# A change to a kernel

A Trainium2 kernel in raw Bass. Each change is traced through the code before it is run; then its result is given, and at the end why.

## The inputs

From the reference program:

~~~python
D_MODEL = 1024
BATCH = 1
SEQ = 1024
DEPTH = 1
D_MIX = D_MODEL
D_POOL = D_MIX // 2
POOL_WINDOWS = (2, 4, 8, 16)
N_POOL_GROUPS = len(POOL_WINDOWS)
POOL_GROUP = D_POOL // N_POOL_GROUPS
HEAD_DIM = 64
D_ATTN = D_MIX - D_POOL
N_HEADS = D_ATTN // HEAD_DIM
N_KV_HEADS = 2
GQA_GROUP = N_HEADS // N_KV_HEADS
D_KV = N_KV_HEADS * HEAD_DIM
WINDOW = 128
BLOCK = 128
IN_WIDTHS = (D_POOL, D_POOL, D_ATTN, D_KV, D_KV, D_ATTN)
D_IN = sum(IN_WIDTHS)
EPS = 1e-6
NEG_INF = -1e30
CHUNK = 64
Q_BLOCK = 128
H_FOX = 8
H_CHK = 8
W_FOX = H_FOX * HEAD_DIM
W_CHK = H_CHK * HEAD_DIM
LEFT_CHUNKS = 8
MAX_REL = 128
N_REL = 2 * MAX_REL + 1
N_BRANCH = 2
D_FF = 4 * D_MODEL
NEG = -1e30
N_IN = 3 * W_FOX + H_FOX + 3 * W_CHK + N_BRANCH * D_MODEL
SPLITS = tuple(np.cumsum([W_FOX, W_FOX, W_FOX, H_FOX, W_CHK, W_CHK, W_CHK]).tolist())
_drawn_inputs = setup_inputs
def setup_inputs(seed=0):
    out = dict(first_inputs(seed))
    for name, value in second_inputs(seed + 1).items():
        if name != "x":
            out[name + "_2"] = value
    return out
def setup_inputs(seed=0):
    import zlib
    import numpy as np
    out = dict(_drawn_inputs(seed))
    spreads = {}
    factors = {'attn_sinks': 5.432,
     'norm1_2': 8.0,
     'rel_bias_2': 3.264,
     'norm2_2': 3.597,
     'final_norm_2': 2.673}
    for name, (base, spread) in spreads.items():
        noise = np.random.default_rng([zlib.crc32(name.encode()), seed]).standard_normal(out[name].shape)
        drawn = base * np.exp(spread * noise) if base else spread * noise
        out[name] = __import__('jax').numpy.asarray(drawn.astype(out[name].dtype))
    for name, factor in factors.items():
        out[name] = (out[name] * factor).astype(out[name].dtype)
    return out
~~~

## The kernel

This version passes the check below. Parts that the changes do not touch are left out, as marked.

~~~python
from contextlib import ExitStack
import concourse.bass as bass
from concourse import mybir
ALU = mybir.AluOpType
ACT = mybir.ActivationFunctionType
F32 = mybir.dt.float32
F32R = mybir.dt.float32r
BF16 = mybir.dt.bfloat16
P = 128
S = 1024
D = 1024
NB = S // P
KT = D // P
HALF = 512
HD = 64
NH = 8
EPS = 1e-6
BIG = 1e30
BAND = 5 * P
REL = BAND + P - 1
POOL_WINDOWS = (2, 4, 8, 16)
PAD = 16
G_POOL = 0
G_K1, G_V1 = 8, 9
G_SWA = 10
G_OUT1 = 18
G_FORGET = 26
G_HEADS2 = 27
G_GATES2 = 51
G_OUT2 = 75
G_MLP = 83
G_END = 147
C_POOL, C_PGATE, C_Q, C_K, C_V, C_AGATE = 0, 512, 1024, 1536, 1664, 1792
C_QA, C_KA, C_VA, C_F, C_QC, C_KC, C_VC, C_GA, C_GB = 0, 512, 1024, 1536, 1544, 2056, 2568, 3080, 4104
CONST_LOADS = 9
CONSTS_MADE = 14
SWA, CHK, FOX = 0, 1, 2
KEY_BLOCKS = {SWA: 2, FOX: 8, CHK: 5}
PAIRS = 4
FILL = {SWA: (1, 1, 1, 1, 1, 1, 1, 1, 1, 1, 1, 1, 1, 0, 1, 0, 1, 1),
        CHK: (2, 2, 2, 2, 2, 2, 2, 2, 1, 1, 1, 0, 0, 1, 0, 1, 1, 2),
        FOX: (2, 2, 2, 2, 2, 2, 2, 2, 1, 1, 1, 1, 0, 0, 0, 1, 1, 2)}
def chunk_ends(kind):
    ends, total = [], 0
    for n, steps in enumerate(FILL[kind]):
        total += steps
        if steps and total % KT == 0:
            ends.append(n)
    return ends
ENDS = {k: chunk_ends(k) for k in FILL}
def keys_of(kind, qb):
    n = min(qb + 1, KEY_BLOCKS[kind])
    return qb + 1 - n, n
def units_of(kind):
    out, first = [], 0
    for qb in range(NB):
        for hh in range(2):
            k0, n = keys_of(kind, qb)
            groups = [(k0 + a, min(4, n - a)) for a in range(0, n, 4)]
            out.append((qb, hh, groups, first))
            first += len(groups)
    return out, first
def score_parts(nk):
    if nk == 1:
        return [2 * P]
    if nk == 5:
        return [3 * P, 2 * P]
    return [min(4, nk - a) * P for a in range(0, nk, 4)]
def score_at(nk):
    parts = score_parts(nk)
    return HALF - parts[0] if len(parts) == 2 else 0
UNITS = {k: units_of(k)[0] for k in (SWA, FOX, CHK)}
GROUPS = {k: units_of(k)[1] for k in (SWA, FOX, CHK)}
GROUP0 = {SWA: 0, CHK: PAIRS * GROUPS[SWA], FOX: PAIRS * (GROUPS[SWA] + GROUPS[CHK])}
class Count:
    def __init__(self, eng, sem):
        self.eng, self.sem, self.at, self.n = eng, sem, 0, 0
    def done(self, ins):
        ins.then_inc(self.sem, 1)
        self.n += 1
    def wait(self):
        self.eng.wait_ge(self.sem, self.at + self.n)
    def loop(self, times, per, body):
        start = self.at + self.n
        with self.eng.Fori(0, times) as i:
            self.at, self.n = start + i * per, 0
            body(i)
            assert self.n == per, (self.n, per)
        self.at, self.n = start + times * per, 0
def build(nc, x, w_in, pool_w, pool_scale, attn_sinks, w_out, norm_pre, norm_post, norm1_2, w_in_2,
          forget_bias_2, rel_tail, w_branch_a_2, w_branch_b_2, w_out_2, norm2_2, w_up_2, w_down_2,
          final_norm_2, out):
    c_rows = nc.dram_tensor("c_rows", (NH, S), F32, kind="Internal").ap()
    rel_rows = nc.dram_tensor("rel_rows", (NH, 768), F32, kind="Internal").ap()
    rel_copies = nc.dram_tensor("rel_copies", (NH, P * REL), F32, kind="Internal").ap()
    x1_store = nc.dram_tensor("x1_store", (P, KT, S), F32, kind="Internal").ap()
    base = (nc.sbuf_base + 31) // 32 * 32
    KB = 1024
    used = {"top": base}
    def place(name, shape, dtype, offset):
        return nc.alloc_sbuf_tensor_at(name, shape, dtype, offset=offset)
    def keep(name, shape, dtype):
        size = 4 if dtype in (F32, F32R) else 2
        for n in shape[1:]:
            size *= n
        t = place(name, shape, dtype, used["top"])
        used["top"] += (size + 31) // 32 * 32
        return t
# ... lines 109 to 135 left out
    X = place("X", [P, KT, S], F32, X0)
    O0 = X0 + 32 * KB
    O = place("O", [P, KT, S], F32, O0)
    T0 = O0 + 32 * KB
    def t_at(name, shape, dtype, kib):
        return place(name, shape, dtype, T0 + kib * KB)
# ... lines 142 to 152 left out
    tmp = t_at("tmp", [P, S], F32, 0)
# ... lines 154 to 169 left out
    BUF = {SWA: dict(q=[q_st[0], q_swa1], kh=[k_hi[0]] * 2, kl=[k_lo[0]] * 2, v=[v_seq[0]] * 2,
# ... lines 171 to 190 left out
    def f32(ap):
        return ap.bitcast(F32)
    with ExitStack() as ctx:
        ps = ctx.enter_context(nc.psum_tensor("ps", [P, 8, HALF], F32))
        def pair(n):
            return ps[:, 2 * n:2 * n + 2, :].rearrange("p b n -> p (b n)")
        def bank(n, cols=HALF):
            return ps[:, n, 0:cols]
        def sem(name):
            return ctx.enter_context(nc.semaphore(name))
# ... lines 201 to 208 left out
        pairs_free = sem("pairs_free")
# ... lines 210 to 220 left out
        rstd_ready = sem("rstd_ready")
# ... lines 222 to 237 left out
        turned_copied = sem("turned_copied")
# ... lines 239 to 275 left out
        def _(sp):
            def load(before, slot, src):
                if before is not None:
                    sp.wait_ge(weights_split, before - 1)
                    sp.sem_inc(slots_begun)
                sp.dma_start(raw[:, slot], src).then_inc(raw_loaded[slot], 16)
            def chunk(g, w, col, w_second=None, first=False):
                if not isinstance(col, int):
                    col = sp.snap(col)
                for half in range(2):
                    if w_second is None:
                        src = w[:, 4 * half:4 * half + 4, bass.ds(col, P)]
                    else:
                        src = (w, w_second)[half][:, :, bass.ds(col, P)]
                    load(None if first else 2 * g + half, half, src)
# ... lines 291 to 332 left out
        def _(pool):
# ... lines 334 to 351 left out
            made.wait()
            pool.affine_select(out=outside[:], in_=outside[:], compare_op=ALU.is_ge, fill=BIG,
                               base=-1, pattern=[[1, 256]], channel_multiplier=-1).then_inc(consts_made, 1)
            for h in range(NH):
                pool.memset(slopes[:, h:h + 1], 2.0 ** -(h + 1)).then_inc(consts_made, 1)
            pool.memset(mean_w[:], 1.0 / D).then_inc(consts_made, 1)
            pool.memset(ones[:], 1.0).then_inc(consts_made, 1)
            def chunk(g, first=False):
                for half in range(2):
                    pool.wait_ge(raw_loaded[half], 16 * (g + 1))
                    if not first:
                        pool.wait_ge(halves_done, 2 * g + half - 1)
                    pool.tensor_tensor(w_hi[:, half].rearrange("p k n -> p (k n)"),
                                       raw[:, half].rearrange("p k n -> p (k n)"),
                                       ones[:, 0:1].broadcast_to([P, 4 * P]), ALU.mult).then_inc(hi_made, 1)
                    pool.wait_ge(hi_made, 2 * g + half + 1)
                    pool.tensor_tensor(w_lo[:, half], raw[:, half], f32(w_hi[:, half]),
                                       ALU.subtract).then_inc(weights_split, 1)
            def chunks(g0, g1):
                with pool.Fori(g0, g1) as g:
                    chunk(g)
# ... lines 373 to 380 left out
        def _(pe):
            def k_step(g, k, to, dist_, hi=h_hi, lo=h_lo, ready=None, split=None, order=None):
                half, kk = k // 4, k % 4
                if order is None:
                    order, slot = 2 * g + half, half
                else:
                    slot = order % 2
                if k == 0:
                    pe.wait_ge(pairs_free, g + 3 - dist_)
                if kk == 0:
                    pe.wait_ge(weights_split, order + 1)
                if ready is not None:
                    pe.wait_ge(ready[0], ready[1] + k)
                dst = to if split is None or half == 0 else split
                first = k == 0 or (split is not None and kk == 0)
                last = k == KT - 1 or (split is not None and kk == 3)
                w1, w2 = w_hi[:, slot, kk], w_lo[:, slot, kk]
                for n in range(2):
                    c = slice(n * HALF, (n + 1) * HALF)
                    o = bank(2 * dst + n)
                    pe.matmul(o, w1, hi[:, k, c], start=first, stop=False)
                    pe.matmul(o, w1, lo[:, k, c], start=False, stop=False)
                    mm = pe.matmul(o, w2, hi[:, k, c], start=False, stop=last)
                if kk == 3:
                    mm.then_inc(halves_done, 1)
            def chunk(g, to, dist_=2, **operand):
                for k in range(KT):
                    k_step(g, k, to, dist_, **operand)
            def mean_square(n):
                pe.wait_ge(summed, KT * (n + 1))
                for b in range(NB):
                    mm = pe.matmul(ps[:, 6, b:b + 1], sumsq[:, b * P:(b + 1) * P], mean_w[:],
                                   start=True, stop=True)
                mm.then_inc(mean_done, 1)
            def spread_rms(n):
                pe.wait_ge(diag_made, n + 1)
                for b in range(2):
                    mm = pe.matmul(bank(6 + b), ones[:], diag[:, b * HALF:(b + 1) * HALF],
                                   start=True, stop=True)
                mm.then_inc(spread_done, 1)
            def turn_v(g_v, pair_no, group0):
                pe.wait_ge(pairs_free, g_v + 3)
                pe.wait_ge(turned_copied, 1 + group0)
                for b in range(NB):
                    mm = pe.transpose(ps[:, 6 + b // 4, (b % 4) * P:(b % 4 + 1) * P],
                                      tmp[:, b * P:(b + 1) * P], ident[:])
                mm.then_inc(v_turned, 1)
            def turn_heads(pair_no, qb):
                pe.wait_ge(o_scaled, 1 + 16 * pair_no + 2 * qb + 2)
                pe.wait_ge(heads_stored, 1 + pair_no * NB + qb)
                pe.transpose(bank(3, P), o_seq[:, qb % 2], ident[:]).then_inc(heads_turned, 1)
            def attention(kind, pair_no, group0, st, kv=None, g_v=None, v_no=None, g_next=None, fill=3):
                buf, units = BUF[kind], UNITS[kind]
                u0 = pair_no * 16
                steps = [(g_next + c, k) for c in range(fill) for k in range(KT)] if fill else []
                at = 0
                def scores(n):
                    qb, hh, _, _ = units[n]
                    head = hh if kv is None else kv
                    k0, nk = keys_of(kind, qb)
                    pe.wait_ge(masked, 1 + u0 + n)
                    lhs = buf["q"][st][:, hh, qb * P:(qb + 1) * P]
                    key, parts, start = k0 * P, score_parts(nk), score_at(nk)
                    for i, w in enumerate(parts):
                        cols = slice(key, key + w)
                        o = ps[:, 4 + i, start:start + w]
                        pe.matmul(o, lhs, buf["kh"][st][:, head, cols], start=True, stop=False)
                        if kind == FOX and i == len(parts) - 1:
                            diagonal = nk * P - P - (key - k0 * P) + start
                            pe.matmul(ps[:, 4 + i, diagonal:diagonal + P], ident_b[:], causal_b[:],
                                      start=False, stop=False, skip_group_check=True)
                        mm = pe.matmul(o, lhs, buf["kl"][st][:, head, cols], start=False, stop=True)
                        key, start = key + w, 0
                    mm.then_inc(scored, 1)
                def turn(n):
                    _, _, groups, g = units[n]
                    k0 = groups[0][0]
                    pe.wait_ge(probs_ready, u0 + n + 1)
                    for gi, (kb, cnt) in enumerate(groups):
                        pe.wait_ge(turned_copied, 1 + group0 + max(g + gi - 1, 0))
                        for b in range(cnt):
                            at_ = (kb - k0 + b) * P
                            mm = pe.transpose(ps[:, 6 + (g + gi) % 2, b * P:(b + 1) * P],
                                              buf["probs"][:, n % 2, at_:at_ + P], ident[:])
                        mm.then_inc(turned, 1)
                def weigh(n):
                    _, hh, groups, g = units[n]
                    head = hh if kv is None else kv
                    pe.wait_ge(o_scaled, 1 + u0 + n)
                    for gi, (kb, cnt) in enumerate(groups):
                        pe.wait_ge(turned_copied, 1 + group0 + (g + gi + 1))
                        for b in range(cnt):
                            mm = pe.matmul(bank(2, HD), buf["probs_t"][:, (g + gi) % 4, b * P:(b + 1) * P],
                                           buf["v"][st][:, kb + b, head * HD:(head + 1) * HD],
                                           start=(gi == 0 and b == 0),
                                           stop=(gi == len(groups) - 1 and b == cnt - 1))
                        mm.then_inc(pv_done, 1)
                for n in range(16 + 2):
                    if n < 16:
                        scores(n)
                    if n >= 2:
                        weigh(n - 2)
                    for _ in range(FILL[kind][n]):
                        if at < len(steps):
                            k_step(*steps[at], 0, 1)
                            at += 1
                    if n == 0 and g_v is not None:
                        turn_v(g_v, pair_no, group0)
                    if n == 0 and pair_no not in (0, PAIRS):
                        turn_heads(pair_no - 1, NB - 1)
                    if n == 1 and g_v is not None:
                        pe.wait_ge(v_ready, v_no)
                    if 1 <= n <= 16:
                        turn(n - 1)
                    if n >= 4 and n % 2 == 0:
                        turn_heads(pair_no, (n - 4) // 2)
            pe.wait_ge(consts_made, 1)
            for i in range(NB):
                pe.wait_ge(x_loaded[i], 16)
                for m in range(2):
                    n = 2 * i + m
                    if n >= 8:
                        pe.wait_ge(x_copied, n - 7)
                    for b in range(4):
                        k = 4 * m + b
                        mm = pe.transpose(ps[:, n % 8, b * P:(b + 1) * P],
                                          x_in[:, i, k * P:(k + 1) * P], ident[:])
                        if n == 0 and b < 3:
                            mm.then_inc((pv_done, heads_turned, turned)[b], 1)
                    mm.then_inc(x_turned, 1)
            pe.wait_ge(x_copied, 2 * NB)
            def mix(g):
                pe.wait_ge(pooled_ready, g + 1)
                pe.wait_ge(cat_ready, g)
                pe.wait_ge(consts_loaded, CONST_LOADS * 16)
                for b in range(2):
                    mm = pe.matmul(bank(4 + b), poolw[:, g], pooled[:, b * HALF:(b + 1) * HALF],
                                   start=True, stop=True)
                mm.then_inc(mixed, 1)
            for g in range(4):
                chunk(G_POOL + 2 * g, 0, ready=(operand_ready, 1))
                for k in range(KT):
                    k_step(G_POOL + 2 * g + 1, k, 1, 2)
                    if g == 0 and k == 5:
                        mean_square(0)
                if g == 0:
                    spread_rms(0)
                mix(g)
            chunk(G_K1, 0)
            chunk(G_V1, 1)
            turn_v(G_V1, 0, 0)
            chunk(G_SWA, 0)
            chunk(G_SWA + 1, 1)
            pe.wait_ge(v_ready, 1)
            for j in range(PAIRS):
                pe.wait_ge(staged, j + 2)
                attention(SWA, j, GROUPS[SWA] * j, j % 2, kv=j // 2, g_next=G_SWA + 2 * (j + 1),
                          fill=2 if j + 1 < PAIRS else 0)
            turn_heads(PAIRS - 1, NB - 1)
            with pe.Fori(0, 4) as i:
                chunk(G_OUT1 + 2 * i, 0, ready=(operand_ready, KT + 1))
                chunk(G_OUT1 + 2 * i + 1, 1)
            mean_square(1)
            spread_rms(1)
            for k in range(KT):
                for n in range(2):
                    k_step(G_FORGET + n, k, n, 2, ready=(operand_ready, 2 * KT + 1),
                           order=2 * (G_FORGET + k // 4) + n)
            chunk(G_HEADS2 + 1, 2, dist_=3)
            mean_square(2)
            for k in range(KT):
                k_step(G_HEADS2 + 2, k, 0, 3)
                if k == 3:
                    spread_rms(2)
            for r in range(2 * PAIRS):
                kind = CHK if r < PAIRS else FOX
                pe.wait_ge(staged, 5 + 2 * (r + 1))
                attention(kind, PAIRS + r, GROUP0[kind] + GROUPS[kind] * (r % PAIRS), r % 2,
                          g_v=G_HEADS2 + 3 * r + 2, v_no=r + 2, g_next=G_HEADS2 + 3 * (r + 1),
                          fill=3 if r < 2 * PAIRS - 1 else 2)
            turn_heads(3 * PAIRS - 1, NB - 1)
            chunk(G_GATES2 + 2, 2, dist_=3, hi=o_hi, lo=o_lo, ready=(branch_ready, 1), split=3)
            with pe.Fori(1, 8) as i:
                g = G_GATES2 + 3 * i
                chunk(g, 0, dist_=2)
                chunk(g + 1, 1, dist_=3)
                chunk(g + 2, 2, dist_=3, hi=o_hi, lo=o_lo, split=3)
            with pe.Fori(0, 4) as i:
                chunk(G_OUT2 + 2 * i, 0, ready=(operand_ready, 3 * KT + 1))
                chunk(G_OUT2 + 2 * i + 1, 1)
            for c in range(4):
                def up(i, b):
                    chunk(G_MLP + 16 * c + 2 * i + b, b, hi=u_hi, lo=u_lo, ready=(operand_ready, 4 * KT + 1))
                first = 0
                if c == 0:
                    up(0, 0)
                    mean_square(3)
                    up(0, 1)
                    spread_rms(3)
                    first = 1
                with pe.Fori(first, 4) as i:
                    up(i, 0)
                    up(i, 1)
                with pe.Fori(0, 4) as i:
                    chunk(G_MLP + 16 * c + 8 + 2 * i, 0, ready=(hidden_ready, KT * c + 1))
                    chunk(G_MLP + 16 * c + 9 + 2 * i, 1)
            pe.wait_ge(pairs_free, G_END + 2)
            for i in range(NB):
                if i >= 4:
# ... lines 590 to 595 left out
        def _(act):
            mine = Count(act, act_steps)
            def load(dst, src):
                act.dma_start(dst, src, allow_slow_non_contiguous=True).then_inc(consts_loaded, 16)
# ... lines 600 to 606 left out
            def operand_hi_k(k, src, gain, hi=h_hi):
                scale = 1.0 if gain is None else gains[:, gain, k:k + 1]
                act.activation(hi[:, k], src[:, k], ACT.Copy, scale=scale).then_inc(operand_hi, 1)
            def square(n, k, src):
                if KT * n + k >= 2:
                    act.wait_ge(summed, KT * n + k - 1)
                act.activation(sq[:, k % 2], src[:, k], ACT.Square).then_inc(squared, 1)
            def inverse_rms(n, readers):
                act.wait_ge(mean_done, n + 1)
                act.activation(rms[:, 1], bank(6, NB), ACT.Sqrt, bias=eps_col[:, 0:1]).then_inc(root_made, 1)
                act.wait_ge(spread_done, n + 1)
                if readers is not None:
                    act.wait_ge(*readers)
                act.activation(rstd[:], pair(3), ACT.Copy).then_inc(rstd_ready, 1)
            def round_q(g, q):
                act.wait_ge(pairs_free, g + 3)
                for hh in range(2):
                    a = slice(0, HD) if hh == 0 else slice(HD, P)
                    act.activation(q[a, hh], tmp[a], ACT.Copy, scale=-(HD ** -0.5)).then_inc(staged_hi, 1)
            def round_k(g, k, heads=(0, 1)):
                act.wait_ge(pairs_free, g + 3)
                for hh in heads:
                    a, b = (slice(0, HD), slice(HD, P)) if hh == 0 else (slice(HD, P), slice(0, HD))
                    for dst in (a, b):
                        act.activation(k[dst, hh], tmp[a], ACT.Copy).then_inc(staged_hi, 1)
            def store_v(n, v):
                act.wait_ge(v_turned, n)
                act.activation(v[:].rearrange("p b n -> p (b n)"), pair(3), ACT.Copy).then_inc(v_ready, 1)
            def attention(kind, pair_no, group0, st, events):
                u0, buf = pair_no * 16, BUF[kind]
                for n in range(16 + 3):
                    if n < 16:
                        qb, hh, _, _ = UNITS[kind][n]
                        cols = keys_of(kind, qb)[1] * P
                        s = n % 2
                        act.wait_ge(masked, 1 + u0 + n + 1)
                        d = n % 4
                        act.wait_ge(o_scaled, 1 + u0 + max(n - 3, 0))
                        if kind == SWA:
                            act.activation(sink_p[:, d:d + 1], pair_c[:, st, hh:hh + 1], ACT.Exp, scale=-1.0,
                                           bias=least[:, s:s + 1])
                        row = buf["probs"][:, s, 0:cols]
                        act.activation(row, row, ACT.Exp, scale=-1.0, bias=least[:, s:s + 1],
                                       accum_out=total[:, d:d + 1]).then_inc(probs_ready, 1)
                    events(n)
                    if 1 <= n <= 16:
                        _, _, groups, g = UNITS[kind][n - 1]
                        for gi, (_, cnt) in enumerate(groups):
                            act.wait_ge(turned, 1 + group0 + (g + gi + 1))
                            act.wait_ge(pv_done, 1 + group0 + max(g + gi - 3, 0))
                            act.activation(buf["probs_t"][:, (g + gi) % 4, 0:cnt * P],
                                           bank(6 + (g + gi) % 2, cnt * P),
                                           ACT.Copy).then_inc(turned_copied, 1)
# ... lines 660 to 678 left out
            for g in range(4):
                act.wait_ge(pairs_free, 2 * g + 1 + 3)
                act.wait_ge(cat_ready, g)
                act.activation(s_gate[:], z_gate[:], ACT.Silu).then_inc(gated, 1)
            round_k(G_K1, k_hi[0])
            store_v(1, v_seq[0])
            def pair_constants(j):
                act.activation(pair_c[:, j % 2, 0:2], sinks[:, 2 * j:2 * j + 2], ACT.Copy, scale=-1.0)
                act.activation(pair_c[:, j % 2, 2:4], slopes[:, 2 * j:2 * j + 2],
                               ACT.Copy).then_inc(pair_consts, 1)
            def gate_of(j):
                act.wait_ge(pairs_free, G_SWA + 2 * j + 1 + 3)
                act.activation(O[:, 4 + j], z_swa[:], ACT.Silu).then_inc(gated, 1)
            pair_constants(0)
            round_q(G_SWA, q_st[0])
            for j in range(PAIRS):
                def events(n):
                    if n == 0:
                        gate_of(j)
                    if j + 1 == PAIRS:
                        return
                    if n == 2:
                        pair_constants(j + 1)
                    if n == ENDS[SWA][0] + 1:
                        round_q(G_SWA + 2 * (j + 1), BUF[SWA]["q"][(j + 1) % 2])
                attention(SWA, j, GROUPS[SWA] * j, j % 2, events)
            act.wait_ge(heads_stored, 1 + 4 * NB)
            act.wait_ge(halves_done, 2 * G_OUT1)
            for k in range(KT):
                operand_hi_k(k, O, None)
            for k in range(KT):
                act.wait_ge(pairs_free, G_OUT1 + k + 3)
                square(1, k, O)
            inverse_rms(1, (pairs_free, G_OUT1 + 2))
            for k in range(KT):
                act.wait_ge(x_updated, k + 1)
# ... lines 715 to 719 left out
            act.wait_ge(band_stored, 16 * NH)
            def load_bias(kind, j, st):
                for hh in range(2):
                    if kind == FOX:
                        act.dma_start(bias_fox[st][hh][:], c_rows[2 * j + hh:2 * j + hh + 1, :].broadcast_to([P, S])
                                      ).then_inc(bias_loaded, 16)
                    else:
                        rows = rel_copies[2 * j + hh:2 * j + hh + 1, P - 1:P - 1 + P * (REL - 1)]
                        act.dma_start(bias_chk[st][:, hh],
                                      rows.rearrange("a (p n) -> p (a n)", n=REL - 1)[:, 0:BAND]
                                      ).then_inc(bias_loaded, 16)
            load_bias(CHK, 0, 0)
            round_q(G_HEADS2, q_st[0])
            round_k(G_HEADS2 + 1, k_hi[0])
            def forget_step(n):
                if n == 2:
                    act.wait_ge(f_scaled, 1)
                    act.activation(f_e[:], f_w[:], ACT.Exp, scale=-1.0).then_inc(f_exp, 1)
                if n == 6:
                    act.wait_ge(f_scaled, 2)
                    act.activation(f_l[:], f_w[:], ACT.Ln).then_inc(f_exp, 1)
                if n == 8:
                    act.wait_ge(f_scaled, 3)
                    act.wait_ge(f_exp, 2)
                    act.activation(f_w[:], f_l[:], ACT.Exp, scale=-1.0).then_inc(f_exp, 1)
            def round_(r):
                kind, st = (CHK if r < PAIRS else FOX), r % 2
                nxt, g = 1 - st, G_HEADS2 + 3 * (r + 1)
                def events(n):
                    if n == 0:
                        store_v(r + 2, v_seq[st])
                    if r == 2 * PAIRS - 1:
                        for b in range(2):
                            if n == ENDS[FOX][b] + 1:
                                act.wait_ge(pairs_free, G_GATES2 + b + 3)
                                act.activation(g_z[:, b], g_z[:, b], ACT.Sigmoid).then_inc(gated, 1)
                        return
                    end_q, end_k = ENDS[kind][:2]
                    if r == 0:
                        forget_step(n)
                    if r == 1 and n == 0:
                        act.wait_ge(c_made, 1)
                        act.dma_start(c_rows, f_e[:]).then_inc(c_stored, 16)
                    if r == 3 and n == 0:
                        act.wait_ge(c_stored, 16)
                    if n == 0:
                        load_bias(CHK if r + 1 < PAIRS else FOX, (r + 1) % PAIRS, nxt)
                    if n == end_q + 1:
                        round_q(g, q_st[nxt])
                    if n == end_k + 1:
                        round_k(g + 1, k_hi[nxt], (0,))
                    if n == end_k + 2:
                        round_k(g + 1, k_hi[nxt], (1,))
                group0 = GROUP0[kind] + GROUPS[kind] * (r % PAIRS)
                act.wait_ge(pv_done, 1 + group0)
                act.wait_ge(masked, 1 + 16 * (4 + r))
                attention(kind, 4 + r, group0, st, events)
            act.wait_ge(x1_stored, 16)
            for r in range(2 * PAIRS):
                round_(r)
            act.wait_ge(heads_stored, 1 + 12 * NB)
            for k in range(KT):
                act.activation(o_hi[:, k], O[:, k], ACT.Copy).then_inc(branch_hi, 1)
            with act.Fori(1, 8) as i:
                for b in range(2):
                    act.wait_ge(pairs_free, G_GATES2 + 3 * i + b + 3)
                    act.activation(g_z[:, b], g_z[:, b], ACT.Sigmoid).then_inc(gated, 1)
            act.wait_ge(halves_done, 2 * (G_OUT2 - 1))
# ... lines 788 to 793 left out
            for k in range(KT):
                act.wait_ge(pairs_free, G_OUT2 + k + 3)
                operand_hi_k(k, X, 3, u_hi)
                square(3, k, X)
            inverse_rms(3, (pairs_free, G_OUT2 + 2))
            act.dma_start(gain_row[:], final_norm_2.rearrange("(a n) -> a n", a=1).broadcast_to([P, D])
                          ).then_inc(gain_loaded, 16)
            for c in range(4):
                def up(i):
                    for b in range(2):
                        g = G_MLP + 16 * c + 2 * i + b
                        act.wait_ge(pairs_free, g + 3)
                        mine.done(act.activation(hid[:, b], relu[:, b], ACT.Square))
                        mine.wait()
                        act.wait_ge(halves_done, 2 * (G_MLP + 16 * c))
                        act.activation(h_hi[:, bass.ds(2 * i + b, 1)].rearrange("p a n -> p (a n)"),
                                       hid[:, b], ACT.Copy).then_inc(hid_hi, 1)
# ... lines 811 to 818 left out
        def _(dve):
            mine = Count(dve, own)
            def operand_lo(s, k, src, gain, hi=h_hi, lo=h_lo):
                dve.wait_ge(operand_hi, KT * s + k + 1)
                if gain is None:
                    ins = dve.tensor_tensor(lo[:, k], src[:, k], f32(hi[:, k]), ALU.subtract)
                else:
                    ins = dve.scalar_tensor_tensor(out=lo[:, k], in0=src[:, k], scalar=gains[:, gain, k:k + 1],
                                                   in1=f32(hi[:, k]), op0=ALU.mult, op1=ALU.subtract)
                ins.then_inc(operand_ready, 1)
            def add_square(n, k):
                dve.wait_ge(squared, KT * n + k + 1)
                if k == 0:
                    if n:
                        dve.wait_ge(mean_done, n)
                    dve.tensor_copy(sumsq[:], sq[:, 0]).then_inc(summed, 1)
                else:
                    dve.wait_ge(summed, KT * n + k)
                    dve.tensor_tensor(sumsq[:], sumsq[:], sq[:, k % 2], ALU.add).then_inc(summed, 1)
            def inverse_root(n):
                dve.wait_ge(root_made, n + 1)
                ms, root, y, t = (rms[:, c] for c in range(4))
                mine.done(dve.tensor_scalar(ms, bank(6, NB), EPS, None, ALU.add))
                step(dve.reciprocal(y, root))
                step(dve.tensor_tensor(t, ms, y, ALU.mult))
                step(dve.tensor_tensor(t, t, y, ALU.mult))
                step(dve.tensor_scalar(t, t, -0.5, 1.5, ALU.mult, ALU.add))
                step(dve.tensor_tensor(y, y, t, ALU.mult))
                for b in range(NB):
                    ins = dve.tensor_scalar(diag[:, b * P:(b + 1) * P], ident[:], y[:, b:b + 1], None, ALU.mult)
                ins.then_inc(diag_made, 1)
            def step(ins):
                mine.done(ins)
                mine.wait()
            def leave(g, to, dst, norm):
                dve.wait_ge(halves_done, 2 * g + 2)
                dve.wait_ge(rstd_ready, norm + 1)
                dve.tensor_tensor(dst, pair(to), rstd[:], ALU.mult).then_inc(pairs_free, 1)
                dve.wait_ge(pairs_free, g + 3)
            def rest_q(hi, q):
                dve.wait_ge(staged_hi, hi)
                for hh in range(2):
                    a, b = (slice(0, HD), slice(HD, P)) if hh == 0 else (slice(HD, P), slice(0, HD))
                    ins = dve.scalar_tensor_tensor(out=q[b, hh], in0=tmp[a], scalar=-(HD ** -0.5),
                                                   in1=f32(q[a, hh]), op0=ALU.mult, op1=ALU.subtract)
                ins.then_inc(staged, 1)
            def rest_k(hi, k, lo, hh):
                dve.wait_ge(staged_hi, hi)
                a, b = (slice(0, HD), slice(HD, P)) if hh == 0 else (slice(HD, P), slice(0, HD))
                for dst in (a, b):
                    ins = dve.tensor_tensor(lo[dst, hh], tmp[a], f32(k[a, hh]), ALU.subtract)
                return ins
            def store(pair_no, qb):
                dve.wait_ge(heads_turned, 1 + pair_no * NB + (qb + 1))
                c = slice(qb * P, (qb + 1) * P)
                if pair_no < PAIRS:
                    o = O[:, 4 + pair_no, c]
                    ins = dve.tensor_tensor(o, bank(3, P), o, ALU.mult)
                else:
                    ins = dve.tensor_copy(O[:, pair_no % (2 * PAIRS), c], bank(3, P))
                ins.then_inc(heads_stored, 1)
            def attention(kind, pair_no, group0, st, events):
                u0, buf, units = pair_no * 16, BUF[kind], UNITS[kind]
                def mask(n):
                    qb, hh, _, _ = units[n]
                    s = n % 2
                    cols = keys_of(kind, qb)[1] * P
                    if kind == FOX:
                        bias = buf["bias"][st][hh][:, 0:cols]
                    else:
                        b0 = KEY_BLOCKS[kind] * P - cols
                        bias = buf["bias"][st][:, hh, b0:b0 + cols]
                    a = score_at(cols // P)
                    dve.wait_ge(scored, u0 + n + 1)
                    if n >= 2:
                        _, _, groups, g = units[n - 2]
                        dve.wait_ge(turned, 1 + group0 + (g + len(groups)))
                    dve.tensor_tensor_reduce(buf["probs"][:, s, 0:cols], pair(2)[:, a:a + cols], bias, 1.0,
                                             pair_c[:, st, hh:hh + 1] if kind == SWA else 3e38,
                                             ALU.add, ALU.min, least[:, s:s + 1]).then_inc(masked, 1)
                def scale(n):
                    qb, hh, groups, g = units[n]
                    s, d = n % 2, n % 4
                    dve.wait_ge(pv_done, 1 + group0 + (g + len(groups)))
                    den = total[:, d:d + 1]
                    if kind == SWA:
                        mine.done(dve.tensor_tensor(inv_total[:, s:s + 1], den, sink_p[:, d:d + 1], ALU.add))
                        mine.wait()
                        den = inv_total[:, s:s + 1]
                    mine.done(dve.reciprocal(inv_total[:, s:s + 1], den))
                    mine.wait()
                    if qb >= 1:
                        dve.wait_ge(heads_turned, 1 + pair_no * NB + (qb - 1))
                    dve.tensor_scalar(o_seq[:, qb % 2, hh * HD:(hh + 1) * HD], bank(2, HD),
                                      inv_total[:, s:s + 1], None, ALU.mult).then_inc(o_scaled, 1)
                for n in range(16 + 2):
                    if n < 16:
                        mask(n)
                    if n >= 2:
                        scale(n - 2)
                    events(n)
                    if n == 1 and pair_no not in (0, PAIRS):
                        store(pair_no - 1, NB - 1)
                    if n >= 5 and n % 2:
                        store(pair_no, (n - 5) // 2)
            dve.memset(pair_c[:], 0.0).then_inc(pairs_free, 1)
            dve.memset(eps_col[:], EPS).then_inc(pairs_free, 1)
            dve.memset(least[:], 0.0).then_inc(masked, 1)
            dve.memset(inv_total[:], 0.0).then_inc(o_scaled, 1)
# ... lines 928 to 946 left out
            for g, w in enumerate(POOL_WINDOWS):
                leave(G_POOL + 2 * g, 0, u_pad[:, PAD:], 0)
                src, sh = u_pad, 1
                for dst in (sum_a, sum_b, sum_a, sum_b)[:g + 1]:
# ... lines 951 to 962 left out
                if g:
                    dve.wait_ge(gated, g)
                leave(G_POOL + 2 * g + 1, 1, z_gate[:], 0)
                dve.wait_ge(gated, g + 1)
                dve.wait_ge(mixed, g + 1)
                dve.scalar_tensor_tensor(out=O[:, g], in0=pair(2), scalar=pscale[:, g:g + 1], in1=s_gate[:],
                                         op0=ALU.mult, op1=ALU.mult).then_inc(cat_ready, 1)
                dve.wait_ge(cat_ready, g + 1)
            leave(G_K1, 0, tmp[:], 0)
            for hh in range(2):
                ins = rest_k(4, k_hi[0], k_lo[0], hh)
            ins.then_inc(staged, 1)
            dve.wait_ge(staged, 1)
            leave(G_V1, 1, tmp[:], 0)
            def bias_of(j):
                dve.wait_ge(pair_consts, j + 1)
                for hh in range(2):
                    ins = dve.scalar_tensor_tensor(out=bias_swa[j % 2][:, hh], in0=dist[:],
                                                   scalar=pair_c[:, j % 2, 2 + hh:3 + hh], in1=outside[:],
                                                   op0=ALU.mult, op1=ALU.max)
                ins.then_inc(bias_masked, 1)
            bias_of(0)
            dve.wait_ge(v_turned, 1)
            leave(G_SWA, 0, tmp[:], 0)
            rest_q(6, q_st[0])
            dve.wait_ge(staged, 2)
            leave(G_SWA + 1, 1, z_swa[:], 0)
            def swa_pair(j):
                g = G_SWA + 2 * (j + 1)
                def events(n):
# ... lines 993 to 996 left out
                    if n == 3:
                        bias_of(j + 1)
                    if n == ENDS[SWA][0]:
                        leave(g, 0, tmp[:], 0)
                    if n == ENDS[SWA][0] + 2:
                        rest_q(4 + 2 * (j + 2), BUF[SWA]["q"][(j + 1) % 2])
                    if n == ENDS[SWA][1]:
                        leave(g + 1, 0, z_swa[:], 0)
                dve.wait_ge(pv_done, 1 + GROUPS[SWA] * j)
                dve.wait_ge(staged, 2 + j)
                dve.wait_ge(bias_masked, j + 1)
                attention(SWA, j, GROUPS[SWA] * j, j % 2, events)
            for j in range(PAIRS):
                swa_pair(j)
            store(PAIRS - 1, NB - 1)
            for k in range(KT):
                operand_lo(1, k, O, None)
            dve.wait_ge(operand_ready, 2 * KT)
            for k in range(KT):
                dve.wait_ge(halves_done, 2 * (G_OUT1 + k) + 2)
                dve.tensor_copy(O[:, k], pair(k % 2)).then_inc(pairs_free, 1)
                add_square(1, k)
            inverse_root(1)
            dve.wait_ge(rstd_ready, 2)
            def add_post(k):
                if k >= 2:
                    dve.wait_ge(x_updated, k - 1)
                dve.scalar_tensor_tensor(out=addend[:, k % 2], in0=O[:, k], scalar=gains[:, 1, k:k + 1],
                                         in1=rstd[:], op0=ALU.mult, op1=ALU.mult).then_inc(addend_made, 1)
            add_post(0)
            for k in range(KT):
                if k + 1 < KT:
                    add_post(k + 1)
                operand_lo(2, k, X, 2)
            dve.wait_ge(halves_done, 2 * G_HEADS2 + 2)
            dve.tensor_copy(f_z[:], pair(0)[0:NH]).then_inc(pairs_free, 1)
            for k in range(KT):
                add_square(2, k)
            inverse_root(2)
            leave(G_HEADS2, 1, tmp[:], 2)
            rest_q(12 + 2, q_st[0])
            dve.wait_ge(staged, 6)
            leave(G_HEADS2 + 1, 2, tmp[:], 2)
            for hh in range(2):
                ins = rest_k(12 + 6, k_hi[0], k_lo[0], hh)
            ins.then_inc(staged, 1)
            dve.wait_ge(staged, 7)
            leave(G_HEADS2 + 2, 0, tmp[:], 2)
            dve.wait_ge(x1_stored, 16)
            def mask_band(r, st):
                dve.wait_ge(bias_loaded, 32 * (r + 1))
                for hh in range(2):
                    dve.memset(bias_chk[st][0:HD, hh, 576:640], BIG)
                    ins = dve.memset(bias_chk[st][HD:P, hh, 0:64], BIG)
                ins.then_inc(bias_masked, 1)
            mask_band(0, 0)
            def forget_step(n):
                if n == 0:
                    step(dve.tensor_tensor(f_z[:], f_z[:], rstd[0:NH], ALU.mult))
                if n == 1:
                    step(dve.tensor_scalar(f_z[:], f_z[:], fbias[:, 0:1], None, ALU.add))
                    dve.scalar_tensor_tensor(out=f_w[:], in0=f_z[:], scalar=-1.0, in1=f_z[:], op0=ALU.mult,
                                             op1=ALU.max).then_inc(f_scaled, 1)
                if n == 5:
                    dve.wait_ge(f_exp, 1)
                    dve.tensor_scalar(f_w[:], f_e[:], 1.0, None, ALU.add).then_inc(f_scaled, 1)
                if n == 6:
                    dve.wait_ge(f_scaled, 2)
                    dve.scalar_tensor_tensor(out=f_e[:], in0=f_w[:], scalar=-1.0, in1=f_e[:],
                                             op0=ALU.add, op1=ALU.subtract).then_inc(f_scaled, 1)
                if n == 11:
                    dve.wait_ge(f_exp, 3)
                    dve.wait_ge(f_scaled, 3)
                    step(dve.tensor_tensor(f_w[:], f_e[:], f_w[:], ALU.mult))
                if n == 12:
                    step(dve.tensor_tensor(f_l[:], f_l[:], f_w[:], ALU.subtract))
                if n == 13:
                    step(dve.scalar_tensor_tensor(out=f_z[:], in0=f_z[:], scalar=0.0, in1=f_l[:],
                                                  op0=ALU.min, op1=ALU.subtract))
                if n == 14:
                    step(dve.memset(f_w[:], 1.0))
                if n == 15:
                    dve.tensor_tensor_scan(f_e[:], f_w[:], f_z[:], 0.0, ALU.mult, ALU.add).then_inc(c_made, 1)
            def round_(r):
                kind, st = (CHK if r < PAIRS else FOX), r % 2
                nxt, g = 1 - st, G_HEADS2 + 3 * (r + 1)
                hi = 12 + 6 * (r + 1)
                def events(n):
                    if r == 2 * PAIRS - 1:
                        for b in range(2):
                            if n == ENDS[FOX][b]:
                                leave(G_GATES2 + b, 0, g_z[:, b], 2)
                        return
                    end_q, end_k, end_v = ENDS[kind]
                    if r == 0:
                        forget_step(n)
                    if n == end_q:
                        dve.wait_ge(v_turned, r + 2)
                        leave(g, 0, tmp[:], 2)
                    if n == end_q + 1:
                        rest_q(hi + 2, q_st[nxt])
                    if n == end_k:
                        dve.wait_ge(staged, 5 + 2 * (r + 1) + 1)
                        leave(g + 1, 0, tmp[:], 2)
                    if n == end_k + 2:
                        rest_k(hi + 4, k_hi[nxt], k_lo[nxt], 0)
                    if n == end_k + 3:
                        rest_k(hi + 6, k_hi[nxt], k_lo[nxt], 1).then_inc(staged, 1)
                    if n == end_v:
                        dve.wait_ge(staged, 5 + 2 * (r + 2))
                        leave(g + 2, 0, tmp[:], 2)
                    if n == end_k + 5 and r + 1 < PAIRS:
                        mask_band(r + 1, nxt)
                group0 = GROUP0[kind] + GROUPS[kind] * (r % PAIRS)
                dve.wait_ge(pv_done, 1 + group0)
                dve.wait_ge(bias_loaded, 32 * (r + 1))
                dve.wait_ge(bias_masked, PAIRS + min(r + 1, PAIRS))
                attention(kind, PAIRS + r, group0, st, events)
            for r in range(2 * PAIRS):
                round_(r)
            store(3 * PAIRS - 1, NB - 1)
            dve.wait_ge(heads_stored, 1 + 12 * NB)
            dve.wait_ge(x1_stored, 16)
            for k in range(KT):
                dve.wait_ge(branch_hi, k + 1)
                dve.tensor_tensor(o_lo[:, k], O[:, k], f32(o_hi[:, k]), ALU.subtract).then_inc(branch_ready, 1)
            def merge_branches(i):
                g = G_GATES2 + 3 * i
                dve.wait_ge(halves_done, 2 * (g + 2) + 2)
                dve.wait_ge(gated, 8 + 2 * i + 2)
                dve.tensor_tensor(g_m[:, 0], pair(2), g_z[:, 0], ALU.mult)
                dve.tensor_tensor(g_m[:, 1], pair(3), g_z[:, 1], ALU.mult).then_inc(pairs_free, 1)
                dve.wait_ge(pairs_free, g + 2 + 3)
                dve.tensor_tensor(merge[:, bass.ds(i, 1)].rearrange("p a n -> p (a n)"), g_m[:, 0], g_m[:, 1],
                                  ALU.add).then_inc(merged, 1)
                dve.wait_ge(merged, i + 1)
            merge_branches(0)
            def gates(i):
                for b in range(2):
                    leave(G_GATES2 + 3 * i + b, b, g_z[:, b], 2)
            with dve.Fori(1, 7) as i:
                gates(i)
# ... lines 1139 to 1143 left out
            operand_lo(3, KT - 1, merge, None)
            def add_to_residual(g, to, n):
                dve.wait_ge(halves_done, 2 * g + 2)
                row = X[:, bass.ds(n, 1)].rearrange("p a n -> p (a n)")
                dve.tensor_tensor(row, pair(to), row, ALU.add).then_inc(pairs_free, 1)
            for k in range(KT):
                dve.wait_ge(x1_loaded[k], 16)
# ... lines 1151 to 1154 left out
            for c in range(4):
                with dve.Fori(0, 4) as i:
                    for b in range(2):
# ... lines 1158 to 1160 left out
                        dve.scalar_tensor_tensor(out=relu[:, b], in0=pair(b), scalar=0.0, in1=rstd[:],
                                                 op0=ALU.max, op1=ALU.mult).then_inc(pairs_free, 1)
                        dve.wait_ge(hid_hi, KT * c + 2 * i + b + 1)
                        row = bass.ds(2 * i + b, 1)
# ... lines 1165 to 1167 left out
                with dve.Fori(0, 4) as i:
                    for b in range(2):
                        g = G_MLP + 16 * c + 8 + 2 * i + b
                        dve.wait_ge(pairs_free, g + 2)
                        add_to_residual(g, b, 2 * i + b)
            dve.wait_ge(gain_loaded, 16)
# ... lines 1174 to 1181 left out
_ORDER = ["x", "w_in", "pool_w", "pool_scale", "attn_sinks", "w_out", "norm_pre", "norm_post", "norm1_2",
          "w_in_2", "forget_bias_2", "rel_tail", "w_branch_a_2", "w_branch_b_2", "w_out_2", "norm2_2",
          "w_up_2", "w_down_2", "final_norm_2"]
def kernel(**inputs):
# ... lines 1186 to 1194 left out
    for name in _ORDER:
        a = np.ascontiguousarray(given[name])
        arrays[f"in_{name}"] = a
        args.append(nc.dram_tensor(f"in_{name}", a.shape, mybir.dt.from_np(a.dtype), kind="ExternalInput").ap())
    out = nc.dram_tensor("out", (1, S, D), F32, kind="ExternalOutput").ap()
# ... lines 1200 to 1203 left out
~~~

## The check

Each version is built for the chip and then run in the instruction-level simulator with its race detector on. The run must end, and the outputs must be finite and agree with the reference within bounds. A version can fail by a data race, a semaphore race, a deadlock, NaN or inf, wrong values, a read of memory that it has not written, or a refusal by the build. The simulator fills memory that was never written with NaN and refuses most reads of bytes that still belong to an earlier tile. The race detector takes semaphore waits and drains, with what follows from them, as order. Queue order serves between TensorE's matmuls and transposes, except in the row-tile case below; on another engine it does not order a compute instruction's write after an earlier compute instruction's read, whatever the distance. It also counts as data races, when nothing orders them, two engines on one PSUM bank and 32-partition quadrant, reads included; two matmuls from different row tiles of one tiling mode into one bank and quadrant; and two Pool instructions in which different Q7 cores both read or both write the same 16 partitions, the cores being counted from each operand's start partition. A wait on an engine's compute instruction covers its earlier compute instructions. Most reads of SBUF or PSUM bytes last written under another tensor's name are refused, padding included.

## Change 1, to the kernel above

~~~diff
--- before.py
+++ after.py
@@ -429,11 +429,17 @@
                 pe.wait_ge(o_scaled, 1 + 16 * pair_no + 2 * qb + 2)
                 pe.wait_ge(heads_stored, 1 + pair_no * NB + qb)
                 pe.transpose(bank(3, P), o_seq[:, qb % 2], ident[:]).then_inc(heads_turned, 1)
-            def attention(kind, pair_no, group0, st, kv=None, g_v=None, v_no=None, g_next=None, fill=3):
+            def attention(kind, pair_no, group0, st, kv=None, g_v=None, v_no=None, g_next=None, fill=3,
+                          ahead=False):
                 buf, units = BUF[kind], UNITS[kind]
                 u0 = pair_no * 16
-                steps = [(g_next + c, k) for c in range(fill) for k in range(KT)] if fill else []
-                at = 0
+                steps = [(g_next + c, k, 0, 1) for c in range(fill) for k in range(KT)] if fill else []
+                fills, at = list(FILL[kind]), 0
+                if ahead:
+                    steps = [(g, k, to, 2 if g == g_next + 1 else 1) for g, k, to, _ in steps[KT:]]
+                    fills[:ENDS[kind][1] + 1] = [1] * KT
+                for n in reversed(range(18)):
+                    fills[n] -= min(fills[n], max(0, sum(fills) - len(steps)))
                 def scores(n):
                     qb, hh, _, _ = units[n]
                     head = hh if kv is None else kv
@@ -478,12 +484,11 @@
                 for n in range(16 + 2):
                     if n < 16:
                         scores(n)
+                    for _ in range(fills[n]):
+                        k_step(*steps[at])
+                        at += 1
                     if n >= 2:
                         weigh(n - 2)
-                    for _ in range(FILL[kind][n]):
-                        if at < len(steps):
-                            k_step(*steps[at], 0, 1)
-                            at += 1
                     if n == 0 and g_v is not None:
                         turn_v(g_v, pair_no, group0)
                     if n == 0 and pair_no not in (0, PAIRS):
@@ -552,12 +557,13 @@
                 k_step(G_HEADS2 + 2, k, 0, 3)
                 if k == 3:
                     spread_rms(2)
+            chunk(G_HEADS2 + 3, 1, dist_=3)
             for r in range(2 * PAIRS):
                 kind = CHK if r < PAIRS else FOX
                 pe.wait_ge(staged, 5 + 2 * (r + 1))
                 attention(kind, PAIRS + r, GROUP0[kind] + GROUPS[kind] * (r % PAIRS), r % 2,
                           g_v=G_HEADS2 + 3 * r + 2, v_no=r + 2, g_next=G_HEADS2 + 3 * (r + 1),
-                          fill=3 if r < 2 * PAIRS - 1 else 2)
+                          fill=3 if r < 2 * PAIRS - 1 else 2, ahead=r == 0)
             turn_heads(3 * PAIRS - 1, NB - 1)
             chunk(G_GATES2 + 2, 2, dist_=3, hi=o_hi, lo=o_lo, ready=(branch_ready, 1), split=3)
             with pe.Fori(1, 8) as i:
@@ -1024,9 +1030,10 @@
                 dve.scalar_tensor_tensor(out=addend[:, k % 2], in0=O[:, k], scalar=gains[:, 1, k:k + 1],
                                          in1=rstd[:], op0=ALU.mult, op1=ALU.mult).then_inc(addend_made, 1)
             add_post(0)
-            for k in range(KT):
-                if k + 1 < KT:
-                    add_post(k + 1)
+            add_post(1)
+            for k in range(KT):
+                if k + 2 < KT:
+                    add_post(k + 2)
                 operand_lo(2, k, X, 2)
             dve.wait_ge(halves_done, 2 * G_HEADS2 + 2)
             dve.tensor_copy(f_z[:], pair(0)[0:NH]).then_inc(pairs_free, 1)
@@ -1092,7 +1099,7 @@
                         forget_step(n)
                     if n == end_q:
                         dve.wait_ge(v_turned, r + 2)
-                        leave(g, 0, tmp[:], 2)
+                        leave(g, 1 if r == 0 else 0, tmp[:], 2)
                     if n == end_q + 1:
                         rest_q(hi + 2, q_st[nxt])
                     if n == end_k:
~~~

### Trace

1. Hunks in diff order.
 - PE `attention` gains `ahead`. `steps` become 4-tuples (g, k, to, dist_). `fills` is a trimmed copy of `FILL[kind]`; with `ahead` the first chunk is dropped and the first entries become 1.
 - The PE loop runs `k_step(*steps[at])` before `weigh(n - 2)` instead of after it.
 - Before the r loop, `chunk(G_HEADS2 + 3, 1, dist_=3)` fills pair 1 (banks 2 and 3). Round r = 0 passes `ahead=r == 0`.
 - DVE `add_post` runs two ahead (`addend`, `x_updated`, `addend_made`).
 - DVE `leave(g, 1 if r == 0 else 0, tmp[:], 2)` reads pair 1 in round 0.

2. Fill counts. `FILL[CHK]` gives running sums 2, 4, 6, 8 at n = 0..3, 16 at n = 7 and 24 at n = 17, so `ENDS[CHK]` = [3, 7, 17].
 - With `ahead`, `steps[KT:]` holds 16 steps. `fills[:8] = [1]*8` replaces eight entries by eight; the tail 1,1,1,0,0,1,0,1,1,2 sums to 8. The total is 16, so nothing is trimmed and `at` stays in range.
 - SWA with `fill=0` trims every entry to 0. SWA with fill 2 has 16 against 16. The last FOX round has 24 against 16, and the reversed trim removes the final 8. No index leaves `steps`.

3. Can the early chunk start and finish? At k = 0 it waits `pairs_free >= G_HEADS2 + 3 + 3 - 3 = G_HEADS2 + 3`. `leave(G_HEADS2, 1, tmp[:], 2)` ends with `dve.wait_ge(pairs_free, g + 3)`, the same count, and is the last reader of pair 1. The weights keep g order, so `weights_split >= order + 1` and `halves_done` agree with Pool's sequence. The chunk closes on that leave.

4. The next chunk in round 0 is (G_HEADS2 + 4, k, 0, 2), waiting `pairs_free >= G_HEADS2 + 5`. That is `leave(G_HEADS2 + 2, 0, ...)`, which frees pair 0 before the attention. Its last step is at n = 7, where DVE runs `leave(g + 1, 0, ...)`. The third chunk starts at n = 8 with dist 1, waiting for that leave. Pair 0 is in order.

5. Does moving the fill before `weigh` create a cycle? In round 1, chunk 2 begins at PE n = 4 and waits for DVE's leave at n = 3. DVE n = 3 needs `scale(1)`, hence `weigh(1)` at PE n = 3, already issued. The chunk's last steps at n = 3 precede that `weigh(1)`. In SWA the step at n = 8 needs the leave at n = 7, which follows `scale(5)` and so `weigh(5)` of PE n = 7. In FOX the ends at 3 and 7 behave as in CHK. No cycle appears.

6. Who else writes pair 1 in round 0? `weigh` writes `bank(2, HD)`, and `turn_heads` writes `bank(3, P)`. Both banks belong to pair 1, which now holds chunk G_HEADS2 + 3 until DVE reads it. The question is whether the read comes before the first `weigh`.
 - DVE n = 2: `mask(2)`, then `scale(0)`, which waits `pv_done >= 1 + group0 + 1`, that is, `weigh(0)` complete; then `events(2)`.
 - DVE n = 3: `mask(3)`, `scale(1)` (needs `weigh(1)`), and then `events(3)` with `leave(g, 1, tmp[:], 2)`, since `end_q` = 3.
 - PE n = 2: `weigh(0)` waits only `o_scaled >= 1 + u0` and `turned_copied`. Neither depends on the leave. It writes bank 2 columns 0..63 with `start=True`.
 
 So `weigh(0)` and `weigh(1)` replace 64 columns of the query projection before DVE copies it. Those writes are ordered with the leave through `pv_done`, so by themselves they spoil values without a race.

7. Is the next write ordered with the leave? At PE n = 4 `weigh(2)` writes bank 2 on all 128 partitions. Its waits and what they imply:
 - `scores(4)` earlier in the iteration waits `masked >= 1 + u0 + 4`, meaning `mask(3)`, which DVE issues before `scale(1)` and before the leave.
 - The fill step at n = 4 is k = 4 of G_HEADS2 + 4. With k nonzero there is no `pairs_free` wait; `weights_split` is Pool's, and Pool's printed waits there are on `raw_loaded`, `halves_done` and `hi_made`.
 - `o_scaled >= 1 + u0 + 2` is `scale(1)`, again before the leave.
 - `turned_copied` for unit 2 comes from ACT at n = 3, after ACT's wait on `mask(3)`. ACT's `events(3)` in round 0 has `end_q + 1` = 4 still ahead, so it has not waited for this leave's `pairs_free`.
 
 None covers the leave. A wait on `scale(1)` covers DVE's earlier instructions, and the leave is later. In the same n = 4 iteration `turn_heads(pair_no, 0)` waits `o_scaled >= 1 + u0 + 2` and `heads_stored`, then writes `bank(3, P)`, also read by the leave. Only `scores(5)`, waiting for `mask(4)`, first follows the leave.

8. From the other side, does the leave wait for `weigh(2)`? It waits `v_turned >= 2`, `halves_done >= 2g + 2` and `rstd_ready >= 3`, all satisfied earlier. So DVE reads banks 2 and 3 with TensorE writing them, unordered both ways. The Trainium skill's PSUM page says a TensorE write and a VectorE read on one bank and quadrant at once raise a collision, with reads returning wrong data; the simulator's detector counts this as a race. The old code read pair 0 here, which the attention does not touch outside the fill steps, so this conflict is new.

9. The DVE `add_post` change. `add_post(k + 2)` waits `x_updated >= k + 1`, so slot k % 2 is rewritten only after X row k was updated. `add_post(1)` needs no wait, the second slot being fresh. At k = 0 DVE waits for `x_updated >= 1`, needing only `addend_made` 1, already issued. At k = 5, the last trip that adds, `add_post(7)` waits for 6. The Pool consumer is not printed; the counts agree with the old formula, merely issued one trip earlier.

10. Weighing. Steps 2 to 5 and 9 leave no refusal or deadlock. Step 6 gives certain wrong query values, seen only when outputs are compared. Step 7 gives an unordered PE write against the DVE read of banks 2 and 3 in round 0, present in the order graph on every schedule and reported during the run, before any comparison. The forecast is a data race first, on pair 1 between `weigh(2)` or `turn_heads` and `leave(g, 1, ...)`.

Verdict before the run: it fails with a data race (chance of passing: 3 in 100).

### Result

The version failed with a data race.

~~~text
PsumBankConflict: PSUM bank conflict (core 0): PE WRITE(ps) and the earlier DVE READ(ps) both use PSUM bank 2, partitions 0-31, and nothing orders them: the earlier instruction is DVE instruction #566 and engine PE is only synchronized with DVE instructions through #565.
Prior Instruction I-11791 : DVE TensorTensor wait:S[rstd_ready]>=3 out=[dt.float32@tmp_87_set:[[1024, 128], [1, 1024]]] in=[dt.float32@ps_set+1024:[[4096, 128], [1, 1024]], dt.float32@rstd_54_set:[[1024, 128], [1, 1024]]] op=AluOpType.mult  update:S[pairs_free]++1
Current Instruction I-3286 :  PE Matmult wait:S[turned_copied]>=68 out=[dt.float32@ps_set+1024:[[4096, 128], [1, 64]]] in=[dt.float32@v_seq0_94_set:[[1024, 128], [1, 64]], dt.float32@probs_t_97_set+1024:[[2048, 128], [1, 128]]] start_tensor_calc=True stop_tensor_calc=False tile_size=(128, 128) tile_position=(0, 0) 
~~~

## Trying a fix

Steps 6 to 8 found this: PE's `weigh` matmul into bank 2 is unordered with DVE #566, the `leave` of pair 1; PE is synchronized only through #565. The read must precede `mask(1)`, which `scores(2)` awaits before `weigh(0)`; moving it to n = 0 does that.

~~~diff
--- before.py
+++ after.py
@@ -1098,5 +1098,5 @@
                     if r == 0:
                         forget_step(n)
-                    if n == end_q:
+                    if n == (end_q if r else 0):
                         dve.wait_ge(v_turned, r + 2)
                         leave(g, 1 if r == 0 else 0, tmp[:], 2)
~~~

In round 0 the leave now precedes `mask(1)`. PE waits for that mask in `scores(2)`, before `weigh(0)` and the first `turn_heads`, so banks 2 and 3 are read whole. The new wait on `turn_v` at n = 0 closes no cycle: PE needs only `mask(0)` and the freed pair 0 there. `tmp` keeps the query until `rest_q` at n = 4. What remains is a second fault in the moved fills or in left-out lines. Chance of passing: 88 in 100.

The patched version passed the check.

The run confirms that no race is left and that outputs agree; the patched version was not run on a chip. The patch cures both the race and the overwritten columns. It gives up holding the query chunk in pair 1 until n = 3. "must precede `mask(1)`" holds only where no wait is added. "PE needs only `mask(0)`" omits `weights_split` and `turned_copied`, and PE does not wait for `mask(0)` at n = 0: the `masked` wait of `scores(0)` counts only the earlier masks, and `scores(1)` is the first to wait for `mask(0)`. The other hunks have no run of their own.

## Why change 1 failed

The check's bank rule, also the PSUM page's, decides it: accesses by two engines to one bank and quadrant need an order, whichever columns they use. On a chip, overlap of the two could raise an error and return wrong data to the read. Before the change no order was needed here, because the round-0 query chunk went to pair 0, banks 0 and 1, while `weigh` and `turn_heads` used banks 2 and 3.

The trace in hindsight. Steps 6 to 8 decided it, and they hold. Step 10 named the failure that the run then showed. Step 9 rests partly on the unprinted Pool consumer, which the patched version's pass supports. The overwritten columns of step 6 were a second fault that the race report did not show; in the patched version the leave comes before `mask(1)`, and so before `weigh(0)`.

To carry over. When a prefetched matmul result is parked in PSUM banks that a later loop also writes, check that its evacuation is ordered before the loop's first write there, and that the evacuation does not itself sit behind that write.
